# A change to a kernel

A Trainium2 kernel in Tile. Each change is traced through the code before it is run; then its result is given, and at the end why.

## The inputs

From the reference program:

~~~python
D_MODEL = 1024
BATCH = 1
SEQ = 512
DEPTH = 1
EPS = 1e-6
GLA_HEADS = 4
GLA_HDK = 48
GLA_HDV = 96
GLA_DK = GLA_HEADS * GLA_HDK
GLA_DV = GLA_HEADS * GLA_HDV
GLA_LR = 16
GLA_TAU = 16.0
GLA_CHUNK = 64
SB_HEADS = 6
SB_HD = 64
SB_W = SB_HEADS * SB_HD
SB_BLOCK = 128
POOL_WINDOWS = (2, 4, 8, 16)
POOL_GROUPS = 4
POOL_GC = 64
POOL_W = POOL_GROUPS * POOL_GC
POOL_MAX = 16
D_MIX = GLA_DV + SB_W + POOL_W
PROJ_SIZES = (GLA_DK, GLA_DK, GLA_DV, GLA_DV, GLA_LR, SB_W, SB_W, SB_W, POOL_W)
D_PROJ = GLA_DK * 2 + GLA_DV * 2 + GLA_LR + SB_W * 3 + POOL_W
MOE_GROUPS = 4
MOE_EPG = 8
N_EXPERTS = MOE_GROUPS * MOE_EPG
MOE_TOPK = 2
D_EXPERT = 256
PLE_DIM = 256
kernel_name = "hybrid_gla_stickbreak_pool_hmoe"
_drawn_inputs = setup_inputs
def setup_inputs(seed: int = 0) -> dict:
    key = jax.random.key(seed)
    ks = jax.random.split(key, 24)
    L, D = DEPTH, D_MODEL
    nrm = lambda k, shape, s: jax.random.normal(k, shape, jnp.float32) * s
    gain = lambda k, shape: 1.0 + 0.02 * jax.random.normal(k, shape, jnp.float32)
    return {
        "x": nrm(ks[0], (BATCH, SEQ, D), 1.0),
        "p": nrm(ks[1], (DEPTH, BATCH, SEQ, PLE_DIM), 1.0),
        "norm1_g": gain(ks[2], (L, D)),
        "w_in": nrm(ks[3], (L, D, D_PROJ), D ** -0.5),
        "gla_w_lr2": nrm(ks[4], (L, GLA_LR, GLA_DK), GLA_LR ** -0.5),
        "gla_b_lr": nrm(ks[5], (L, GLA_DK), 0.1),
        "gla_norm_g": gain(ks[6], (L, GLA_HDV)),
        "pool_w": nrm(ks[7], (L, POOL_GROUPS, POOL_GC, POOL_GC), POOL_GC ** -0.5),
        "pool_scale": gain(ks[8], (L, POOL_W)),
        "w_out": nrm(ks[9], (L, D_MIX, D), D_MIX ** -0.5),
        "norm2_g": gain(ks[10], (L, D)),
        "router_group_w": nrm(ks[11], (L, D, MOE_GROUPS), D ** -0.5),
        "router_group_b": nrm(ks[12], (L, MOE_GROUPS), 0.01),
        "router_exp_w": nrm(ks[13], (L, D, N_EXPERTS), D ** -0.5),
        "router_exp_b": nrm(ks[14], (L, N_EXPERTS), 0.01),
        "exp_w_gate": nrm(ks[15], (L, N_EXPERTS, D, D_EXPERT), D ** -0.5),
        "exp_w_up": nrm(ks[16], (L, N_EXPERTS, D, D_EXPERT), D ** -0.5),
        "exp_w_down": nrm(ks[17], (L, N_EXPERTS, D_EXPERT, D), D_EXPERT ** -0.5),
        "ple_norm_g": gain(ks[18], (L, D)),
        "ple_gate_w": nrm(ks[19], (L, D, D), D ** -0.5),
        "ple_gate_b": nrm(ks[20], (L, D), 0.01),
        "ple_proj_w": nrm(ks[21], (L, PLE_DIM, D), PLE_DIM ** -0.5),
        "final_norm_g": gain(ks[22], (D,)),
    }
def setup_inputs(seed=0):
    import zlib
    import numpy as np
    out = dict(_drawn_inputs(seed))
    spreads = {}
    factors = {'gla_norm_g': 14.157,
     'pool_scale': 11.63,
     'router_group_b': 8.0,
     'router_exp_b': 18.707,
     'ple_norm_g': 64.0,
     'ple_gate_b': 64.0,
     'final_norm_g': 8.01,
     'norm2_g': 4.388}
    for name, (base, spread) in spreads.items():
        noise = np.random.default_rng([zlib.crc32(name.encode()), seed]).standard_normal(out[name].shape)
        drawn = base * np.exp(spread * noise) if base else spread * noise
        out[name] = __import__('jax').numpy.asarray(drawn.astype(out[name].dtype))
    for name, factor in factors.items():
        out[name] = (out[name] * factor).astype(out[name].dtype)
    return out
~~~

## The kernel

This version passes the check below. Parts that the changes do not touch are left out, as marked.

~~~python
from contextlib import ExitStack, nullcontext
import concourse.bass as bass
import concourse.tile as tile
from concourse import mybir
from concourse._compat import with_exitstack
F32 = mybir.dt.float32
F32R = mybir.dt.float32r
BF = mybir.dt.bfloat16
I32 = mybir.dt.int32
U32 = mybir.dt.uint32
U8 = mybir.dt.uint8
AF = mybir.ActivationFunctionType
ALU = mybir.AluOpType
PSUM = bass.MemoryType.PSUM
P = 128
S = 512
D = 1024
NT = S // P
KC = D // P
EPS = 1e-6
# ... lines 21 to 39 stand in the diff
        i = self.n[use] = self.n.get(use, -1) + 1
        banks = self.USES[use]
        return self.pool.tile([P, 512], F32, name=name, tag=f"b{banks[i % len(banks)]}")
def rsqrt_cols(nc, pool, ms, n, tag, K):
    r = pool.tile([P, n], F32, name=tag, tag=tag, bufs=2)
    nc.gpsimd.tensor_tensor(r, ms, K["mhalf"][:, :n], ALU.pow)
    return r
# ... lines 47 to 49 left out
def out_proj(nc, K, mixh, mixl, hf, t, ks):
    p = K["ps"]("po", "pj")
    n = 0
    ts_, hs = slice(t * P, (t + 1) * P), slice(hf * 512, hf * 512 + 512)
# ... lines 54 to 62 left out
def mixers(ctx, tc, A, K, dbg):
    nc = tc.nc
    V, SC, PE, G = nc.vector, nc.scalar, nc.tensor, nc.gpsimd
    ident, mix, ps = K["ident"], K["mix"], K["ps"]
    sv = mix.tile([P, NT, 512], F32, name="sv", tag="m0")[:, :, :384]
    chunk = {}
    for i, js in ((3, (2, 3)), (1, (4, 5)), (2, (6, 7))):
# ... lines 70 to 75 left out
    pp = pctx.enter_context(tc.tile_pool(name="proj", bufs=1, side="left"))
# ... lines 77 to 93 left out
    sb = sbctx.enter_context(tc.tile_pool(name="sb", bufs=1, side="right"))
# ... lines 95 to 101 left out
    def pj():
        return ps("pj", "pj")
# ... lines 104 to 130 left out
        SC.activation(xh[k], xr[k], AF.Copy, scale=g1[:, k:k + 1])
# ... lines 132 to 149 left out
    ms = pp.tile([P, NT], F32, name="ms")
# ... lines 151 to 156 left out
        for _ in range(n):
            PE.matmul(p, z[:, :P], z, start=True, stop=True)
    def rms_cols():
        pm = ps("pm", "po")
# ... lines 161 to 165 left out
        pr = ps("pr", "po")
# ... lines 167 to 169 left out
    def proj_T(j, blocks, at={}):
# ... lines 171 to 179 left out
        def rest():
            for (_, out, scale), q in zip(blocks, p):
                if isinstance(out, list):
                    for i, o in enumerate(out):
                        V.tensor_tensor(o, q[64 * i:64 * i + 64], R[64 * i:64 * i + 64], ALU.mult)
                elif scale is None:
                    V.tensor_tensor(out, q, R, ALU.mult)
                else:
                    V.scalar_tensor_tensor(out, q, scale, R, ALU.mult, ALU.mult)
        return rest
    def proj_tok(j, out, at={}, lr=None):
        p = [pz() if j == 1 else pj() for _ in range(3)] + [ps("po", "po") if j == 6 else pz()]
# ... lines 192 to 261 left out
        po = ps("po", "po")
# ... lines 263 to 287 left out
        SC.activation(y, p, AF.Copy, scale=pcol[:, 2 + c:3 + c])
# ... lines 289 to 291 left out
        SC.activation(tmp, tmp, AF.Exp, scale=-1.0)
        SC.activation(tmp, tmp, AF.Ln, bias=1.0)
# ... lines 294 to 306 left out
    def qk(j, *which, at={}):
        src = [half("sq")[:, :S] for _ in which]
        out = proj_T(j, [(i, x, 0.125 if kind == "q" else None) for x, (i, kind, c) in zip(src, which)], at)
        def rest():
            out()
            for x, (i, kind, c) in zip(src, which):
                if c not in sqk:
                    sqk[c] = K["eu"].tile([P, 4, S], F32R, name="sqk", tag=f"u{4 + c}")
                for e in range(2):
                    own, other = slice(64 * e, 64 * e + 64), slice(64 - 64 * e, 128 - 64 * e)
                    if kind == "q":
                        q = sqk[c][:, e]
                        SC.activation(q[own], x[own], AF.Copy)
                        V.tensor_tensor(q[other], x[own], q[own].bitcast(F32), ALU.subtract)
                    else:
                        k = sqk[c][:, 2 + e]
                        SC.activation(k[own], x[own], AF.Copy)
                        SC.activation(k[other], x[own], AF.Copy)
                        V.tensor_tensor(skl[own, c], x[own], k[own].bitcast(F32), ALU.subtract)
        return rest
    with tc.manual_schedule(engines={mybir.EngineType.PE}):
        warm(9)
        rest = qk(0, (0, "q", 0), (1, "k", 0), (2, "q", 1), at={7: rms_cols})
# ... lines 330 to 346 left out
        for i, src in enumerate((x[48:64, 0], x[112:, 0], x[48:64, 1])):
# ... lines 348 to 358 left out
    K["wo"] = {}
    for k in WO_EARLY:
        w = K["wo"][k] = K["eu"].tile([P, 2, D], F32R, name="wo", tag=f"u{k}")
        for hf in range(2):
            raw = pp.tile([P, 2, 400], F32, name="wraw", tag="wraw", bufs=3).rearrange("p k n -> p (k n)")[:, :512]
            hs = slice(hf * 512, hf * 512 + 512)
            nc.sync.dma_start(raw, A["w_out"][k][:, hs])
# ... lines 366 to 372 stand in the diff
    parts = (step for t in range(NT) for hf in range(2) for step in out_proj(nc, K, mixh, mixl, hf, t, WO_EARLY))
    def fill(n):
        for _ in range(n):
            next(parts, None)
    gctx = ExitStack()
    gl = gctx.enter_context(tc.tile_pool(name="gl", bufs=1, side="right"))
    E1 = gl.tile([P, 2, S], F32, name="E1")
# ... lines 380 to 395 left out
    pe.enter_context(tc.manual_schedule(engines={mybir.EngineType.PE}))
# ... lines 397 to 469 left out
    def finish(t):
        p = ps("pt", "z")
        for c in range(3):
            PE.transpose(p[:, c * P:(c + 1) * P], o[:, t, c * P:(c + 1) * P], ident)
        pv = p[:, :384].rearrange("p (c n) -> p c n", c=3)
        ts_ = slice(t * P, (t + 1) * P)
        SC.activation(m[:, :, 0, ts_], pv[:, :2], AF.Copy)
        SC.activation(mixh[2][:, ts_], pv[:, 2], AF.Copy)
        V.tensor_tensor(m[:, :, 1, ts_], pv[:, :2], m[:, :, 0, ts_].bitcast(F32), ALU.subtract)
        V.tensor_tensor(mixl[2][:, ts_], pv[:, 2], mixh[2][:, ts_].bitcast(F32), ALU.subtract)
# ... lines 480 to 496 left out
def body(tc, A, out, dbg=None, stage=9):
    nc = tc.nc
    G = nc.gpsimd
    with ExitStack() as ctx:
        K = {}
        per = ctx.enter_context(tc.tile_pool(name="per", bufs=1, side="left"))
        K["mix"] = ctx.enter_context(tc.tile_pool(name="mix", bufs=1, side="right"))
        K["ident"] = per.tile([P, P], F32, name="ident")
        K["mhalf"] = per.tile([P, 16], F32, name="mhalf")
        G.memset(K["mhalf"], -0.5)
        K["eu"] = ctx.enter_context(tc.tile_pool(name="eu", bufs=1, side="left"))
        K["ps"] = Banks(ctx.enter_context(tc.tile_pool(name="ps", bufs=1, space=PSUM)))
# ... lines 509 to 512 left out
def ffn(ctx, tc, A, K, mixh, mixl, out, dbg, stage):
    nc = tc.nc
    V, SC, PE, G = nc.vector, nc.scalar, nc.tensor, nc.gpsimd
    AX = mybir.AxisListType.X
    ident, mix = K["ident"], K["mix"]
    dram = ctx.enter_context(tc.tile_pool(name="dram", bufs=1, space=bass.MemoryType.DRAM))
    ul = ctx.enter_context(tc.tile_pool(name="ul", bufs=1, side="left"))
    cw = ctx.enter_context(tc.tile_pool(name="cw", bufs=1, side="left"))
    mw = ctx.enter_context(tc.tile_pool(name="mw", bufs=1, side="left"))
    ur = ctx.enter_context(tc.tile_pool(name="ur", bufs=1, side="right"))
    h1 = K["h1"]
    ring = [(ul, f"u{i}") for i in range(3, NL)] + [(K["eu"], f"u{k}") for k in WO_EARLY]
# ... lines 525 to 528 left out
    slot_of = {}
    def unit(dt, shape, slot=None):
        slot = slot or ring.pop(0)
        u = slot[0].tile(shape, dt, name="unit", tag=slot[1])
        slot_of[id(u)] = slot, u
        return u
    def free(*us):
        ring.extend(slot_of[id(u)][0] for u in us)
    def big(n, dt=F32, shape=(P, D)):
        return mw.tile(list(shape), dt, name="big", tag=f"big{n}")
    def xt_half(hf, dt=F32):
        return mw.tile([P, 4, P], dt, name="xT", tag=f"xT{hf}")
    order = ExitStack()
    order.enter_context(tc.manual_schedule(engines={mybir.EngineType.SP}))
    g2c = cw.tile([P, KC], F32, name="g2c")
# ... lines 544 to 554 stand in the diff
        raws = [unit(F32, [P, 2, D], slot) for slot in raw_slots]
        for i, k in enumerate(WO_LATE):
            raw = raws[i // 2][:, i % 2]
            nc.sync.dma_start(raw, A["w_out"][k])
            wo[k] = unit(F32R, [P, 2, D], wo_slots[i])
            SC.activation(wo[k][:, 0], raw, AF.Copy)
            (V if i >= 2 else G).tensor_tensor(wo[k][:, 1], raw, wo[k][:, 0].bitcast(F32), ALU.subtract)
    def part(hf, t, ks):
        for _ in out_proj(nc, K, mixh, mixl, hf, t, ks):
            pass
    slab, loads = {}, []
    def load_units(m=96):
        while ring and m and len(slab) < 96:
            n, m = len(slab), m - 1
            n = n - n % 6 + (0, 3, 1, 4, 2, 5)[n % 6]
            slab[n] = unit(F32, [P, 2048])
            loads.append(nc.sync.dma_start(slab[n], A["w_exp"][n // 3, n % 3]).ins)
            if len(loads) > AHEAD:
                tc.add_manual_dep(loads[-1], loads[-1 - AHEAD].name,
                                  mybir.DependencyInfo(mybir.DependencyClass.Sync, mybir.DependencyReason.DATA))
    load_wo()
    load_units(6)
    nc.sync.dma_start(g2c, A["norm2_c"])
    nc.sync.dma_start(rw, A["router_w"])
# ... lines 579 to 587 stand in the diff
    nc.sync.dma_start(pW, A["ple_proj_w"])
    eo = [mix.tile([P, 2, D], F32, name="eo", tag=m) for m in ("m2", "m1")]
    def ple_steps():
        for j in range(8):
            t, hf = j // 2, j % 2
            p = ps("pe", "pe")
# ... lines 594 to 600 stand in the diff
        return [next(ple_left) for _ in range(n)][-1]
# ... lines 602 to 609 stand in the diff
    gp = mw.tile([P, NT, 8], F32, name="gp")
    V.memset(gp, -3.0e38)
    def small(name, n, dt=F32, bufs=2):
        return mw.tile([P, n], dt, name=name, tag=name, bufs=bufs)
    def zt(name):
        return ps(name, "z")
    rt_in = {}
    xg = []
    def route_in(t, hf):
        if hf == 0:
            rt_in[t] = small("ms2", 2), {}, ps("pl", "po")
        ms2, hT, pl = rt_in[t]
        hs = slice(hf * 512, hf * 512 + 512)
        p = zt("xt")
        for k in range(4):
            PE.transpose(p[:, k * P:(k + 1) * P], h1[t][:, (4 * hf + k) * P:(4 * hf + k + 1) * P], ident)
        hT[hf] = xt_half(hf)
# ... lines 627 to 632 stand in the diff
            PE.matmul(pl[:, :36], hT[hf][:, k % 4], rw[:, k], start=(k == 0), stop=(k == KC - 1))
    def route(t):
        (ms2, hT, pl), ms = rt_in[t], small("ms", 1)
        V.tensor_tensor(ms, ms2[:, 0:1], ms2[:, 1:2], ALU.add)
        V.tensor_scalar(ms, ms, 1.0 / D, EPS, ALU.mult, ALU.add)
        r = rsqrt_cols(nc, mw, ms, 1, "rs2", K)
        tn = xg[1] if t == NT - 1 else big(1)
        SC.activation(tn, h1[t], AF.Copy, scale=r)
        nc.sync.dma_start(tnd[t * P:(t + 1) * P, :], tn)
        yield
        lg = small("lg", 32)
        V.scalar_tensor_tensor(gp[:, t, :4], pl[:, :4], r, rb[:, :4], ALU.mult, ALU.add)
        V.scalar_tensor_tensor(lg, pl[:, 4:36], r, rb[:, 4:], ALU.mult, ALU.add)
        yield
        g8, gi = small("g8", 8, bufs=3), small("gi", 8, U32)
        V.max(g8, gp[:, t])
# ... lines 649 to 655 stand in the diff
        V.tensor_scalar(gf, gf, 8.0, None, ALU.mult)
        yield
        pr, ein = small("pr", 32), small("ein", 8)
        V.tensor_tensor(pr.rearrange("p (g e) -> p g e", g=4), lg.rearrange("p (g e) -> p g e", g=4),
                        oh[:, :, None].to_broadcast([P, 4, 8]), ALU.mult)
        yield
        V.tensor_reduce(ein, pr.rearrange("p (g e) -> p e g", g=4), AX, ALU.add)
# ... lines 663 to 665 left out
        yield
        V.max_index(ei, e8, ein)
        yield
        id2 = small("id2", 2, bufs=3)
        V.tensor_scalar(id2, ei[:, 0:2], gf, None, ALU.add)
        yield
# ... lines 672 to 685 stand in the diff
        ge = few[:, 4:]
        V.tensor_scalar(ngm, g8[:, 0:1], -1.0, None, ALU.mult)
        V.tensor_tensor(d, e8[:, 1:2], e8[:, 0:1], ALU.subtract)
        SC.activation(ge, gp[:, t, :4], AF.Exp, bias=ngm, accum_out=gsum)
        SC.activation(ed, d, AF.Exp)
        yield
        wk, den = small("wk", 2), small("den", 1)
# ... lines 693 to 706 left out
    def run(steps, n=99):
        for _ in range(n):
            if next(steps, 0) == 0:
                return False
        return True
    with tc.manual_schedule(engines={mybir.EngineType.PE}):
        for hf in range(2):
# ... lines 714 to 728 left out
        ring.append((mix, "m3"))
        logits(*halves[-3])
        route_in(*halves[-1])
    if dbg:
        for t in range(NT):
            dbg(f"h1{t}", h1[t])
        dbg("posA", posA.rearrange("p t e -> p (t e)"))
# ... lines 736 to 744 stand in the diff
    xTs = {}
    def slot_sums(i, c0, c1):
        p = ps("sl", "ht")
        for t in range(NT):
            PE.matmul(p[:, c0:c1], Dm[i][:, t].rearrange("p e s -> p (e s)"), Rt[:, t, i, c0:c1], start=(t == 0), stop=(t == NT - 1))
        V.tensor_copy(SL[:, i % 4, c0:c1], p[:, c0:c1])
    def one_hot(i, t):
        if t == 0:
# ... lines 753 to 774 stand in the diff
        for k in range(4):
            PE.transpose(p[:, k * P:(k + 1) * P], xg[i % 2][:, (4 * hf + k) * P:(4 * hf + k + 1) * P], ident)
        V.tensor_tensor(xTs[i, hf], p.rearrange("p (a b) -> p a b", a=4),
                        g2c[:, 4 * hf:4 * hf + 4, None].to_broadcast([P, 4, P]), ALU.mult)
    hid_, out_, DTs = {}, {}, {}
    def gate_up(i, between):
        w = [[slab[6 * i + 3 * e + j] for j in range(3)] for e in range(2)]
        gu = ps("gu", "gu")
        for k in range(KC):
            for e in range(2):
                PE.matmul(gu[64 * e:64 * e + 64], xTs[i, k // 4][:, k % 4, 64 * e:64 * e + 64], w[e][k // 4][:, 512 * (k % 4):512 * (k % 4) + 512],
                          start=(k == 0), stop=(k == KC - 1))
            if k < KC - 1:
                between(k)
        sg, hid = mw.tile([P, 256], F32, name="sg", tag="hidT"), cw.tile([P, 256], F32, name="hid", tag="rw")
        SC.activation(sg, gu[:, :256], AF.Silu)
# ... lines 791 to 804 stand in the diff
        hT = mw.tile([P, 2, P], F32, name="hidT", tag="hidT")
        for f in range(2):
            PE.transpose(pT[:, f], hid[:, f * P:(f + 1) * P], ident)
        SC.activation(hT, pT, AF.Copy)
        between(0)
        o = out_[i] = []
        for hf in range(2):
            dn = ps("dn", "dn")
            for f in range(2):
                for e in range(2):
                    PE.matmul(dn[64 * e:64 * e + 64], hT[:, f, 64 * e:64 * e + 64],
                              w[e][2][:, 1024 * f + 512 * hf:1024 * f + 512 * hf + 512],
                              start=(f == 0), stop=(f == 1))
# ... lines 818 to 851 stand in the diff
        steps = [route(t) for t in (NT - 2, NT - 1)]
        run(steps[0], 7)
        ple(PLE[0])
        logits(NT - 1, 0)
        ple(PLE[1])
        logits(NT - 1, 1)
# ... lines 858 to 883 left out
    for hf in range(2):
        gather_T(0, hf)
    done = ple(1)
    with tc.issue_after(done.ins):
        SC.preload_act_table_set("silu_and_others")
    free(pW)
# ... lines 890 to 1074 stand in the diff
    V.tensor_copy(on, po[:1, :1])
# ... lines 1076 to 1083 stand in the diff
                nc.sync.dma_start(w[j], A["w_exp"][bass.ds(e, 1), j].rearrange("o p n -> (o p) n"))
            oc = mw.tile([P, NT], F32, name="oc")
            nc.sync.dma_start(oc, ocd[bass.ds(e, 1)].rearrange("o p n -> (o p) n"))
            for t in range(NT):
                xr = big(0)
                nc.sync.dma_start(xr, tnd[t * P:(t + 1) * P, :])
                xT = [xt_half(hf) for hf in range(2)]
                for hf in range(2):
                    p = ps("xt", "xt")
# ... lines 1093 to 1096 left out
                gu = ps("gu", "gu")
                for k in range(KC):
                    PE.matmul(gu, xT[k // 4][:, k % 4], w[k // 4][:, 512 * (k % 4):512 * (k % 4) + 512], start=(k == 0), stop=(k == KC - 1))
                sg, hid = mw.tile([P, 256], F32, name="sg", tag="hidT"), cw.tile([P, 256], F32, name="hid", tag="rw")
                SC.activation(sg, gu[:, :256], AF.Silu)
                V.scalar_tensor_tensor(hid, sg, oc[:, t:t + 1], gu[:, 256:], ALU.mult, ALU.mult)
                pT = ps("ht", "ht")[:, :256].rearrange("p (f n) -> p f n", f=2)
                hT = mw.tile([P, 2, P], F32, name="hidT", tag="hidT")
                for f in range(2):
                    PE.transpose(pT[:, f], hid[:, f * P:(f + 1) * P], ident)
                SC.activation(hT, pT, AF.Copy)
                for hf in range(2):
                    dn = ps("dn", "dn")
# ... lines 1110 to 1121 stand in the diff
    g = {k: np.asarray(v) for k, v in inp.items()}
    d = {}
    x = g["x"].reshape(S, D)
    d["x"] = x
    d["xT"] = np.ascontiguousarray(x.T.reshape(KC, P, S))
    cols = lambda v: np.ascontiguousarray(v.reshape(-1, P).T)
    d["norm1_g"] = cols(g["norm1_g"])
# ... lines 1129 to 1134 left out
    gq, gk, gvw, gow, glr, sq, sk, svw, pu = parts
# ... lines 1136 to 1157 left out
    gain = np.where(np.arange(P) % 64 < 48, 48 ** -0.5, 0.0)
# ... lines 1159 to 1163 left out
    same = (i[:, None] // 64) == (i[None, :] // 64)
    below, chunk = i[:, None] <= i[None, :], same / 16.0
    d["triangles"] = np.concatenate([-(i[:, None] >= i[None, :]).astype(f), (chunk * below).astype(f)], 1)
    d["mask"] = (i[:, None] % 64 <= i[None, :64]).astype(f)
    d["w_out"] = g["w_out"][0].reshape(KC, P, D)
    d["norm2_c"] = cols(g["norm2_g"])
    rw = np.concatenate([g["router_group_w"][0], g["router_exp_w"][0]], 1)
    d["router_w"] = np.ascontiguousarray(rw.reshape(KC, P, 36).transpose(1, 0, 2))
    d["router_b"] = np.concatenate([g["router_group_b"][0], g["router_exp_b"][0]])
    cm = np.ones((P, 3, P), f)
# ... lines 1174 to 1186 stand in the diff
    d["ple_gate_b"] = g["ple_gate_b"][0]
    d["ple_norm_c"] = cols(g["ple_norm_g"])
    d["final_norm_g"] = g["final_norm_g"]
    ex = np.empty((32, 3, P, 4, 512), f)
    for n, o in (("exp_w_gate", 0), ("exp_w_up", 256)):
        ex[:, :2, :, :, o:o + 256] = g[n][0].reshape(32, 2, 4, P, 256).transpose(0, 1, 3, 2, 4)
    ex[:, 2] = g["exp_w_down"][0].reshape(32, 2, P, D).transpose(0, 2, 1, 3).reshape(32, P, 4, 512)
# ... lines 1194 to 1199 left out
def kernel(**inputs):
# ... lines 1201 to 1205 left out
    arrays, A = {}, {}
    for n, a in packed.items():
        a = np.ascontiguousarray(a)
        arrays[f"in_{n}_dram"] = a
        A[n] = nc.dram_tensor(f"in_{n}_dram", a.shape, mybir.dt.from_np(a.dtype), kind="ExternalInput").ap()
# ... lines 1211 to 1215 left out
~~~

## The check

Each version is built for the chip and then run in the instruction-level simulator with its race detector on. The run must end, and the outputs must be finite and agree with the reference within bounds. A version can fail by a data race, a semaphore race, a deadlock, NaN or inf, wrong values, a read of memory that it has not written, or a refusal by the build. The simulator fills memory that was never written with NaN and refuses most reads of bytes that still belong to an earlier tile. Tile gives a tile its slot at its first write; tiles of one tag take their slots in the order in which the code first writes them, while other ready work may be reordered; a deadlock over slots is found when the kernel is built.

## Change 1, to the kernel above

~~~diff
--- before.py
+++ after.py
@@ -21,19 +21,18 @@
 NWP = 5
 WO_EARLY = (4, 5, 6, 7)
 WO_LATE = (3, 0, 1, 2)
-ON_POOL = (0, 3, 7)
 W_IN = (384, 400, 384, 384, 256, 384, 384)
 FILL = (8, 3, 0, 1, 0, 1, 0, 1, 0, 1, 1, 1, 4, 2, 2, 2, 9)
 PLE = (2, 1, 2, 3, 1, 2)
 AHEAD = 3
-NR, NL = 4, 9
+NR, NL = 1, 9
 CAP = 64
+CAPG = 160
 def bcast(ap, parts=P):
     return bass.AP(tensor=ap.tensor, offset=ap.offset, ap=[[0, parts]] + [list(a) for a in ap.ap])
 class Banks:
-    USES = {"pj": (0, 1, 2), "z": (3, 4, 5, 6), "po": (7,),
-            "pe": (0, 1, 2), "gu": (0, 1), "dn": (2, 3), "sc": (4, 5), "s4": (4, 5, 2, 3), "pg": (0, 1, 2, 3),
-            "xt": (6,), "ht": (7,)}
+    USES = {"pj": (0, 1, 2), "z": (3, 4, 5, 6), "po": (7,), "pe": (0, 1, 2), "gu": (0,), "pg": (1,), "dn": (2, 3),
+            "sc": (4, 5), "s4": (4, 5), "pt": (1, 0, 2), "xt": (6,), "ht": (7,)}
     def __init__(self, pool):
         self.pool, self.n = pool, {}
     def __call__(self, name, use):
@@ -366,7 +365,7 @@
             split(nc, w[:, 0, hs], w[:, 1, hs], raw)
     sbctx.close()
     pctx.close()
-    hp = ctx.enter_context(tc.tile_pool(name="hp", bufs=1, side="left"))
+    hp = K["hp"] = ctx.enter_context(tc.tile_pool(name="hp", bufs=1, side="left"))
     h1 = K["h1"] = [hp.tile([P, D], F32, name=f"h1_{t}") for t in range(NT)]
     for t in range(NT):
         nc.sync.dma_start(h1[t], A["x"][t * P:(t + 1) * P, :])
@@ -544,11 +543,12 @@
     rw = cw.tile([P, KC, 36], F32, name="rw", tag="rw")
     rb = mw.tile([P, 36], F32, name="rb")
     cm = cw.tile([P, 3, P], BF, name="cm")
-    io = cw.tile([P, 104], F32, name="io")
+    io = cw.tile([P, 361], F32, name="io")
     g3c = cw.tile([P, KC], F32, name="g3c")
-    stri, ones, identb = cm[:, 0], cm[:, 1], cm[:, 2]
-    iota32, iota64 = io[:, 0:32], io[:, 32:96]
-    cmf = cw.tile([P, 384], F32, name="cmf", tag="cmf")
+    stri, ones = cm[:, 0], cm[:, 1]
+    iota32, iota64, iotag = io[:, 0:32], io[:, 32:96], io[:, 104:360]
+    cmf = cw.tile([P, 416], F32, name="cmf", tag="cmf")[:, :384]
+    quads = cw.tile([P, P], F32, name="quads")
     ps = K["ps"]
     wo = K["wo"]
     def load_wo():
@@ -579,9 +579,11 @@
     nc.sync.dma_start(cmf, A["count_m"])
     nc.sync.dma_start(io, A["iotas"])
     nc.sync.dma_start(g3c, A["ple_norm_c"])
+    nc.sync.dma_start(quads, A["quads"])
     load_units(3)
     nc.sync.dma_start(rb, bcast(A["router_b"]))
     load_units(2)
+    hd, eod = dram.tile([S, D], F32, name="hd"), dram.tile([S, D], F32, name="eod")
     pT = big(0)
     nc.sync.dma_start(pT, A["pT"])
     pW = unit(F32, [P, 2, D])
@@ -594,7 +596,9 @@
             for k in range(2):
                 PE.matmul(p, pT[:, k * S + t * P:k * S + (t + 1) * P], pW[:, k, hf * 512:hf * 512 + 512], start=(k == 0), stop=(k == 1))
                 if k:
-                    e = SC.activation(eo[t // 2][:, t % 2, hf * 512:hf * 512 + 512], p, AF.Copy)
+                    e = SC.activation(eo[t // 2][:, t % 2, hf * 512:hf * 512 + 512], p, AF.Copy, scale=0.5)
+                    if hf:
+                        nc.scalar.dma_start(eod[t * P:(t + 1) * P, :], eo[t // 2][:, t % 2])
                 yield e if k else None
     ple_left = ple_steps()
     def ple(n):
@@ -602,8 +606,9 @@
     V.tensor_copy(cm.rearrange("p a b -> p (a b)"), cmf)
     V.tensor_tensor(rw, rw, g2c[:, :, None].to_broadcast([P, KC, 36]), ALU.mult)
     tnd = dram.tile([S, D], F32, name="tnd")
-    Ab = mw.tile([P, NT, 32], BF, name="Ab")
-    pr_ = cw.tile([P, 384], F32, name="pr", tag="cmf")
+    Ab = mw.tile([P, NT, 36], BF, name="Ab")
+    GS = mw.tile([P, NT, 4], F32, name="GS")
+    pr_ = cw.tile([P, 416], F32, name="pr", tag="cmf")
     posA = pr_[:, :128].rearrange("p (t e) -> p t e", t=NT)
     Rt = pr_[:, 128:].bitcast(BF).rearrange("p (t i c) -> p t i c", t=NT, i=16)
     V.tensor_copy(Rt[:, :, :, 6:8], io[:, 96:104].rearrange("p (t o c) -> p t o c", t=NT, o=1).to_broadcast([P, NT, 16, 2]))
@@ -627,6 +632,8 @@
         SC.activation(hT[hf].rearrange("p k n -> p (k n)"), p, AF.Copy)
         junk = mw.tile([P, 512], BF, name="junk", tag="hidT")
         SC.activation(junk, h1[t][:, hs], AF.Square, accum_out=ms2[:, hf:hf + 1])
+        if hf:
+            nc.scalar.dma_start(hd[t * P:(t + 1) * P, :], h1[t])
     def logits(t, hf):
         ms2, hT, pl = rt_in[t]
         for k in range(4 * hf, 4 * hf + 4):
@@ -649,7 +656,7 @@
         yield
         V.max_index(gi, g8, gp[:, t])
         yield
-        gf, oh = small("gf", 1), small("oh4", 4)
+        gf, oh = small("gf", 1), Ab[:, t, 32:36]
         V.tensor_copy(gf, gi[:, 0:1])
         yield
         V.tensor_scalar(oh, iota32[:, :4], gf, None, ALU.is_equal)
@@ -672,14 +679,17 @@
         c0 = small("c0", 32, bufs=3)
         V.tensor_scalar(c0, iota32, id2[:, 0:1], None, ALU.is_equal)
         yield
-        V.scalar_tensor_tensor(Ab[:, t], iota32, id2[:, 1:2], c0, ALU.is_equal, ALU.add)
+        V.scalar_tensor_tensor(Ab[:, t, :32], iota32, id2[:, 1:2], c0, ALU.is_equal, ALU.add)
         chosen[t] = g8, e8, id2, c0
     def position(t):
-        pp = zt("pp")
+        pp, gk, lm = zt("pp"), small("gk", 1), small("lim", 1)
         for j in range(t):
-            PE.matmul(pp[:, :32], ones, Ab[:, j], start=(j == 0), stop=False)
-        PE.matmul(pp[:, :32], stri, Ab[:, t], start=(t == 0), stop=True)
-        V.scalar_tensor_tensor(posA[:, t], Ab[:, t], -1024.0, pp[:, :32], ALU.mult, ALU.add)
+            PE.matmul(pp[:, :36], ones, Ab[:, j], start=(j == 0), stop=False)
+        PE.matmul(pp[:, :36], stri, Ab[:, t], start=(t == 0), stop=True)
+        V.scalar_tensor_tensor(GS[:, t], pp[:, 32:36], 1.0, Ab[:, t, 32:36], ALU.add, ALU.mult, accum_out=gk)
+        V.tensor_scalar(lm, gk, CAPG + 0.5, -1024.0, ALU.is_lt, ALU.mult)
+        V.scalar_tensor_tensor(posA[:, t], Ab[:, t, :32], lm, pp[:, :32], ALU.mult, ALU.add)
+        V.tensor_copy(Rt[:, t, :, 8:9], gk[:, :, None].to_broadcast([P, 16, 1]))
     def weights(t, g8, e8, id2, c0):
         few = small("few", 8, bufs=3)
         ngm, d, ed, gsum = (few[:, i:i + 1] for i in range(4))
@@ -736,9 +746,10 @@
     if stage < 2:
         return
     Dm = {}
-    SL = mw.tile([P, 4, 8], F32, name="SL")
+    SL = mw.tile([P, 4, 9], F32, name="SL")
     wsl = mw.tile([P, 16], F32, name="wsl")
     idx = mw.tile([P, 16], I32, name="idx")
+    idg = mw.tile([P, 4, 2], I32, name="idg")
     xg2 = mix.tile([P, 2, D], F32, name="xg", tag="m0")
     xg += [xg2[:, 0], xg2[:, 1]]
     G.memset(xg[0], 0.0)
@@ -753,22 +764,50 @@
             Dm[i] = mw.tile([P, NT, 2, 64], BF, name="Dm", tag="Dm")
         V.tensor_tensor(Dm[i][:, t], iota64[:, None, :].to_broadcast([P, 2, 64]),
                         posA[:, t, 2 * i:2 * i + 2, None].to_broadcast([P, 2, 64]), ALU.is_equal)
+    def gather(out, src, at, n):
+        G.indirect_dma_start(out=out, out_offset=None, in_=src, in_offset=bass.IndirectOffsetOnAxis(ap=at, axis=0),
+                             bounds_check=n - 1, oob_is_err=False)
     def fetch(i):
-        slot_sums(i, 6 if i < 2 else 0, 8)
+        slot_sums(i, 6 if i < 2 else 0, 9)
         V.scalar_tensor_tensor(idx[:, i:i + 1], SL[:, i % 4, 6:7], 1024.0, SL[:, i % 4, 7:8], ALU.add, ALU.add)
-        G.indirect_dma_start(out=xg[i % 2], out_offset=None, in_=tnd,
-                             in_offset=bass.IndirectOffsetOnAxis(ap=idx[:, i:i + 1], axis=0),
-                             bounds_check=S - 1, oob_is_err=False)
+        gather(xg[i % 2], tnd, idx[:, i:i + 1], S)
     def slots_of(i):
         for t in range(NT):
             one_hot(i, t)
         fetch(i)
     def slot_weights(i):
         if i < 2:
+            for t in range(NT):
+                one_hot(i, t)
             slot_sums(i, 0, 6)
         for e in range(2):
             r = slice(64 * e, 64 * e + 64)
             V.tensor_reduce(wsl[r, i:i + 1], SL[r, i % 4, :6].rearrange("p (c e) -> p e c", e=2)[:, e], AX, ALU.add)
+    quarter = lambda a: a.rearrange("s (q n) -> (s q) n", q=4)
+    grp = {}
+    def group(g):
+        p = ps("sg", "ht")
+        for t in range(NT):
+            Dg = mw.tile([P, 256], BF, name="Dg", tag="Dg", bufs=2)
+            V.tensor_scalar(Dg, iotag, GS[:, t, g:g + 1], None, ALU.is_equal)
+            for c in range(2):
+                PE.matmul(p[:, 2 * c:2 * c + 2], Dg[:, P * c:P * c + P], Rt[:, t, 0, 6:8], start=(t == 0 and c == 0),
+                          stop=(t == NT - 1), skip_group_check=True)
+        no, sg = small("no", 2), small("sg", 4)
+        V.tensor_copy(sg, p[:, :4])
+        s2 = sg.rearrange("p (c k) -> p c k", k=2)
+        V.scalar_tensor_tensor(no, s2[:, :, 0], 1024.0, s2[:, :, 1], ALU.add, ALU.add)
+        V.tensor_copy(idg[:, g, 0:1], no[:, 0:1])
+        V.scalar_tensor_tensor(idg[:, g, 1:2], no[:, 1:2], 4.0, io[:, 360:361], ALU.mult, ALU.add)
+        hg, eg = (K["hp"].tile([P, D], F32, name=n, tag=f"h1_{j + g % 2}") for n, j in (("hg", 0), ("eg", 2)))
+        hx, ex = (mw.tile([P, 256], F32, name=n, tag=n, bufs=2) for n in ("hx", "ex"))
+        for x in ((hg, eg, hx, ex) if g < 2 else ()):
+            G.memset(x, 0.0)
+        gather(hg, hd, idg[:, g, 0:1], S)
+        gather(hx, quarter(hd), idg[:, g, 1:2], 4 * S)
+        gather(eg, eod, idg[:, g, 0:1], S)
+        gather(ex, quarter(eod), idg[:, g, 1:2], 4 * S)
+        grp[g] = hg, eg, hx, ex
     def gather_T(i, hf):
         xTs[i, hf] = xt_half(hf)
         p = ps("xt", "dn" if hf else "xt")
@@ -791,14 +830,9 @@
         V.scalar_tensor_tensor(hid, sg, wsl[:, i:i + 1], gu[:, 256:], ALU.mult, ALU.mult)
         hid_[i] = w, hid
         between(KC - 1)
-    def onehot_T(i):
-        pD = ps("pD", "xt").bitcast(BF)[:, :512].rearrange("p (t n) -> p t n", t=NT)
-        for t in range(NT):
-            PE.transpose(pD[:, t], Dm[i][:, t].rearrange("p e s -> p (e s)"), identb)
-        def rest():
-            DTs[i] = mw.tile([P, NT, P], F32R, name="DT", tag="DT") if i < 15 else xt_half(0, F32R)
-            SC.activation(DTs[i], pD, AF.Copy)
-        return rest
+    def places(i):
+        DTs[i] = mw.tile([P, CAPG], F32R, name="DT", tag="DT", bufs=2)
+        V.tensor_scalar(DTs[i], iotag[:, :CAPG], SL[:, i % 4, 8:9], None, ALU.is_equal)
     def down(i, between=lambda n: None):
         w, hid = hid_[i]
         pT = ps("ht", "ht")[:, :256].rearrange("p (f n) -> p f n", f=2)
@@ -818,34 +852,126 @@
             o2 = big(hf, F32R, (P, 2, 512))
             oh, ol = o2[:, 0], o2[:, 1]
             SC.activation(oh, dn, AF.Copy)
-            if hf:
-                between(2)
             V.tensor_tensor(ol, dn, oh.bitcast(F32), ALU.subtract)
             o.append((oh, ol))
-            if not hf:
-                between(1)
-    def scatter(i, j, use="sc"):
-        DT, o, t, hf = DTs[i], out_[i], j // 2, j % 2
-        sc = ps("sc", use)
+    def scatter(i, hf):
+        sc = ps("sc", "sc")
         for q in range(2):
-            PE.matmul(sc, DT[:, t], o[hf][q], start=(q == 0), stop=(q == 1))
-        y = h1[t][:, 512 * hf:512 * hf + 512]
-        return lambda: V.tensor_tensor(y, y, sc, ALU.add)
-    gr, gw = [], {}
-    def gate_load():
+            PE.matmul(sc, DTs[i][:, :P], out_[i][hf][q], start=(q == 0), stop=(q == 1))
+        y = grp[i // 4][0][:, 512 * hf:512 * hf + 512]
+        V.tensor_tensor(y, y, sc, ALU.add)
+    def scatter_x(i):
+        sc = ps("sc", "sc")[:, :256]
+        for n in range(2):
+            for q in range(4):
+                PE.matmul(sc[32 * q:32 * q + 32], DTs[i][:, P:], out_[i][q // 2][n][:, 256 * (q % 2):256 * (q % 2) + 256],
+                          start=(n == 0), stop=(n == 1))
+        y = grp[i // 4][2]
+        V.tensor_tensor(y, y, sc, ALU.add)
+    gr, rows = [], []
+    def load_last():
         for j in range(4):
             gr.append(unit(F32, [P, 2, D]))
             nc.sync.dma_start(gr[j], A["ple_gate_w"][:, 2 * j:2 * j + 2])
-    def gate_hi(k):
-        w = gw[k] = unit(F32R, [P, 2, D], gw_slots[k])
-        SC.activation(w[:, 0], gr[k // 2][:, k % 2], AF.Copy, scale=g3c[:, k:k + 1])
-    def gate_lo(k):
-        w, raw, g = gw[k], gr[k // 2][:, k % 2], g3c[:, k:k + 1]
-        if k in ON_POOL:
-            G.tensor_tensor(raw, raw, g.to_broadcast([P, D]), ALU.mult)
-            G.tensor_tensor(w[:, 1], raw, w[:, 0].bitcast(F32), ALU.subtract)
+        rows.append(unit(F32, [P, 2, D]))
+        nc.sync.dma_start(rows[0][:, 0], bcast(A["ple_gate_b"]))
+        nc.sync.dma_start(rows[0][:, 1], bcast(A["final_norm_g"]))
+        rows.append(mw.tile([P, 2, 256], F32, name="rowsx"))
+        nc.sync.dma_start(rows[1], A["rows_x"].rearrange("p (a n) -> p a n", a=2))
+    def mean_sq(ms, m):
+        if ms is None:
+            ms = small("ms", 1)
+            V.tensor_scalar(ms, m, 1.0 / D, EPS, ALU.mult, ALU.add)
         else:
-            V.scalar_tensor_tensor(w[:, 1], raw, g, w[:, 0].bitcast(F32), ALU.mult, ALU.subtract)
+            V.scalar_tensor_tensor(ms, m, 1.0 / D, ms, ALU.mult, ALU.add)
+        return ms
+    def junk(n):
+        return mw.tile([P, 512], BF, name="junk", tag="junk")[:, :n]
+    def mix_in(p, r, b, e, h, o, gain, m):
+        n = p.shape[-1]
+        g = mw.tile([P, 512], F32, name="gt", tag="gt", bufs=2)[:, :n]
+        V.scalar_tensor_tensor(g, p, r, b, ALU.mult, ALU.add)
+        SC.activation(g, g, AF.Tanh, scale=0.5)
+        V.scalar_tensor_tensor(g, g, 1.0, e, ALU.add, ALU.mult)
+        V.tensor_tensor(g, g, h, ALU.add)
+        SC.activation(junk(n), g, AF.Square, accum_out=m)
+        V.tensor_tensor(o, g, gain, ALU.mult)
+    def turn(h, hT, hf, use="xt"):
+        p = ps("xt", use)
+        for k in range(4):
+            PE.transpose(p[:, k * P:(k + 1) * P], h[:, (4 * hf + k) * P:(4 * hf + k + 1) * P], ident)
+        V.tensor_tensor(hT[:, 4 * hf:4 * hf + 4], p.rearrange("p (a b) -> p a b", a=4),
+                        g3c[:, 4 * hf:4 * hf + 4, None].to_broadcast([P, 4, P]), ALU.mult)
+    def rms(h):
+        m2 = small("pm", 2)
+        for hf in range(2):
+            SC.activation(junk(512), h[:, hf * 512:hf * 512 + 512], AF.Square, accum_out=m2[:, hf:hf + 1])
+        return rsqrt_cols(nc, mw, mean_sq(mean_sq(None, m2[:, 0:1]), m2[:, 1:2]), 1, "rsp", K)
+    def rms_x(m, tag):
+        p = ps("qs", "ht")[:, :1]
+        PE.matmul(p, quads, m, start=True, stop=True)
+        return rsqrt_cols(nc, mw, mean_sq(None, p), 1, tag, K)
+    def finish(h, e, store, pieces=((0, 0, 512), (1, 0, 512)), use="pg", other=None):
+        hT = mw.tile([P, KC, P], F32, name="hT", tag="hT")
+        ot = mw.tile([P, D], F32, name="ot", tag="ot")
+        m, ms = small("lm", 4), None
+        for hf in range(2):
+            turn(h, hT, hf)
+            yield
+        r = rms(h)
+        for j, (hf, c, n) in enumerate(pieces):
+            if j == 1 and other:
+                yield from other
+            hs = slice(hf * 512 + c, hf * 512 + c + n)
+            p = ps("pg", use)[:, :n]
+            for k in range(KC):
+                PE.matmul(p, hT[:, k], gr[k // 2][:, k % 2, hs], start=(k == 0), stop=(k == KC - 1))
+                if k < KC - 1:
+                    yield
+            mix_in(p, r, rows[0][:, 0, hs], e[:, hs], h[:, hs], ot[:, hs], rows[0][:, 1, hs], m[:, j:j + 1])
+            ms = mean_sq(ms, m[:, j:j + 1])
+            if j < len(pieces) - 1:
+                yield
+        r = rsqrt_cols(nc, mw, ms, 1, "rsl", K)
+        SC.activation(ot[:, :512], ot[:, :512], AF.Copy, scale=r)
+        V.tensor_scalar(ot[:, 512:], ot[:, 512:], r, None, ALU.mult)
+        store(ot)
+        yield
+    def scattered(dst, at, n):
+        def store(o):
+            G.indirect_dma_start(out=dst, out_offset=bass.IndirectOffsetOnAxis(ap=at, axis=0), in_=o, in_offset=None,
+                                 bounds_check=n - 1, oob_is_err=False)
+        return store
+    def finish_x(h, e, store, use="pg"):
+        hT = mw.tile([P, 2, P], F32, name="hTx", tag="hTx")
+        m = small("lmx", 2)
+        p = ps("xt", "xt")[:, :256].rearrange("p (c n) -> p c n", c=2)
+        for c in range(2):
+            PE.transpose(p[:, c], h[:, c * P:(c + 1) * P], ident)
+        V.tensor_tensor(hT.rearrange("p c (q r) -> p c q r", q=4), p.rearrange("p c (q r) -> p c q r", q=4),
+                        g3c.rearrange("p (q c) -> p c q", c=2)[:, :, :, None].to_broadcast([P, 2, 4, 32]), ALU.mult)
+        SC.activation(junk(256), h, AF.Square, accum_out=m[:, 0:1])
+        yield
+        r = rms_x(m[:, 0:1], "rspx")
+        p = ps("pgx", use)[:, :256]
+        for q in range(4):
+            for c in range(2):
+                k = 2 * q + c
+                for w in range(4):
+                    PE.matmul(p[32 * w:32 * w + 32], hT[:, c, 32 * q:32 * q + 32], gr[k // 2][:, k % 2, 256 * w:256 * w + 256],
+                              start=(k == 0), stop=(k == KC - 1))
+            if q < 3:
+                yield
+        o = mw.tile([P, 256], F32, name="ox", tag="ox")
+        mix_in(p, r, rows[1][:, 0], e, h, o, rows[1][:, 1], m[:, 1:2])
+        yield
+        r = rms_x(m[:, 1:2], "rslx")
+        V.tensor_scalar(o, o, r, None, ALU.mult)
+        store(o)
+    def last(g, **how):
+        hg, eg, hx, ex = grp[g]
+        x = finish_x(hx, ex, scattered(quarter(out), idg[:, g, 1:2], 4 * S), how.get("use", "pg"))
+        return finish(hg, eg, scattered(out, idg[:, g, 0:1], S), other=x, **how)
     order.enter_context(tc.manual_schedule(engines={mybir.EngineType.PE}))
     with tc.manual_schedule(engines={mybir.EngineType.DVE}):
         position(1)
@@ -890,185 +1016,58 @@
     hold = dram.tile([1, 1], I32, name="hold")
     nc.sync.dma_start(hold, idx[:1, 1:2])
     load_units()
+    ending = iter(())
     def between(i):
         def go(k):
-            if i > 0 and k in (3, 5, 7):
-                scatter(i - 1, k - 3)()
-                scatter(i - 1, k - 2)()
+            if i > 0 and k == 3:
+                scatter(i - 1, 0)
+                scatter(i - 1, 1)
+            if i > 0 and k == 5:
+                scatter_x(i - 1)
             if k == (0 if i else 3) and i + 2 < 16:
                 slots_of(i + 2)
             if k == 4:
-                for t in range(NT):
-                    one_hot(i, t)
+                places(i)
             if k == (2 if i > 1 else 6):
                 slot_weights(i)
             if k == 5 and i + 1 < 16:
                 gather_T(i + 1, 0)
+            if k == 6 and (i == 0 or i % 4 == 3) and i < 15:
+                group((i + 1) // 4)
+            if k == 7:
+                if i + 1 < 16:
+                    gather_T(i + 1, 1)
+                run(ending, 3)
         return go
-    def behind(i):
-        rest = []
-        def go(n):
-            if n == 0:
-                rest.append(onehot_T(i))
-            if n < 2 and i > 0:
-                scatter(i - 1, 6 + n)()
-            if n == (0 if i == 15 else 1):
-                rest[0]()
-        return go
-    ends = ExitStack()
     for i in range(16):
-        if i == 15:
-            ends.enter_context(tc.manual_schedule(engines={mybir.EngineType.Activation, mybir.EngineType.DVE}))
         gate_up(i, between(i))
         free(*(slab[6 * i + n] for n in (0, 3, 1, 4)))
+        load_units(0 if i == 1 else 96)
+        down(i, lambda n: run(ending, 3))
+        free(slab[6 * i + 2], slab[6 * i + 5])
+        if i == 0:
+            ring += [(mix, "m1"), (mix, "m2")]
+        if i == 1:
+            load_last()
         load_units()
-        if i < 15:
-            gather_T(i + 1, 1)
-            down(i, behind(i))
-        free(slab[6 * i + 2], slab[6 * i + 5])
-        load_units()
-        if i == 14:
-            gate_load()
-            rows = mix.tile([P, 2, D], F32, name="rows", tag="m0")
-            nc.sync.dma_start(rows[:, 0], bcast(A["ple_gate_b"]))
-            nc.sync.dma_start(rows[:, 1], bcast(A["final_norm_g"]))
-    ring += [slot_of[id(u)][0] for u in gr]
-    gw_slots, tT_slots, ov_slots = ring[:KC], ring[KC + 1:KC + 1 + NT], ring[KC + 1 + NT:KC + NT + 4]
-    junk = unit(F32, [P, 2, 512], ring[KC])
-    h3s = unit(F32, [P, 4, 512], ring[KC + NT + 4])
-    def mean_sq(ms, m):
-        if ms is None:
-            ms = small("ms", 1)
-            V.tensor_scalar(ms, m, 1.0 / D, EPS, ALU.mult, ALU.add)
-        else:
-            V.scalar_tensor_tensor(ms, m, 1.0 / D, ms, ALU.mult, ALU.add)
-        return ms
-    hT, rh = {}, {}
-    def turn(t, hf):
-        if hf == 0:
-            hT[t] = unit(F32R, [P, 2, D], tT_slots[t])
-        p = ps("xt", "xt" if hf else "ht")
-        for k in range(4):
-            PE.transpose(p[:, k * P:(k + 1) * P], h1[t][:, (4 * hf + k) * P:(4 * hf + k + 1) * P], ident)
-        hs = slice(hf * 512, hf * 512 + 512)
-        SC.activation(hT[t][:, 0, hs], p, AF.Copy)
-        return lambda: V.tensor_tensor(hT[t][:, 1, hs], p, hT[t][:, 0, hs].bitcast(F32), ALU.subtract)
-    def rms(t):
-        m2 = small("pm", 2)
-        for hf in range(2):
-            SC.activation(junk[:, hf], h1[t][:, hf * 512:hf * 512 + 512], AF.Square, accum_out=m2[:, hf:hf + 1])
-        ms = mean_sq(mean_sq(None, m2[:, 0:1]), m2[:, 1:2])
-        rh[t] = rsqrt_cols(nc, mw, ms, 1, "rsp", K)
-    def prep(t):
-        for hf in range(2):
-            turn(t, hf)()
-        rms(t)
-    def gate(t, p, k, hs, ab, start, stop):
-        ks = slice(k * P, k * P + P)
-        for n, (a, b) in enumerate(ab):
-            PE.matmul(p, hT[t][:, a, ks], gw[k][:, b, hs], start=start and n == 0, stop=stop and n == len(ab) - 1)
-    def finish(t, pieces, first=lambda j, p, hs: None):
-        m, ms, ot = small("lm", 4), None, big(t % 2)
-        h3 = [h3s[:, 2 * (t % 2) + hf] for hf in range(2)]
-        for j, (hf, c, n, p) in enumerate(pieces):
-            hs = slice(hf * 512 + c, hf * 512 + c + n)
-            first(j, p, hs)
-            g = h3[hf][:, c:c + n]
-            V.scalar_tensor_tensor(g, p, rh[t], rows[:, 0, hs], ALU.mult, ALU.add)
-            SC.activation(g, g, AF.Sigmoid)
-            V.tensor_tensor(g, g, eo[t // 2][:, t % 2, hs], ALU.mult)
-            V.tensor_tensor(g, g, h1[t][:, hs], ALU.add)
-            SC.activation(junk[:, hf, c:c + n], g, AF.Square, accum_out=m[:, j:j + 1])
-            V.tensor_tensor(ot[:, hs], g, rows[:, 1, hs], ALU.mult)
-            ms = mean_sq(ms, m[:, j:j + 1])
-        r = rsqrt_cols(nc, mw, ms, 1, "rsl", K)
-        SC.activation(ot[:, :512], ot[:, :512], AF.Copy, scale=r)
-        nc.scalar.dma_start(out[t * P:(t + 1) * P, :512], ot[:, :512])
-        V.tensor_scalar(ot[:, 512:], ot[:, 512:], r, None, ALU.mult)
-        nc.sync.dma_start(out[t * P:(t + 1) * P, 512:], ot[:, 512:])
-    def last(t, at={}):
-        def products(j, p, hs):
-            for k in range(KC):
-                at.get((j, k), int)()
-                gate(t, p, k, hs, ((0, 0), (0, 1), (1, 0)), k == 0, k == KC - 1)
-        pieces = [(0, 0, 512), (1, 0, 512)] if t < NT - 1 else [(0, 0, 512), (1, 0, 256), (1, 256, 256)]
-        finish(t, [(hf, c, n, ps("pg", "pg")[:, :n]) for hf, c, n in pieces], products)
-    def tail(t0):
-        for t in range(t0, NT):
-            last(t, {(0, 4): lambda: prep(t + 1)} if t + 1 < NT else {})
-    def sums(*js):
-        for j in js:
-            scatter(15, j, "s4")()
-    def behind_hid(n):
-        behind(15)(n)
-        if n == 1:
-            gate_hi(0)
-            gate_lo(0)
-        if n == 2:
-            sums(0)
-    pg = [ps("pg", "pg") for _ in range(2)]
-    def gate_0(k, ab):
-        for hf in range(2):
-            gate(0, pg[hf], k, slice(hf * 512, hf * 512 + 512), ab, k == 0 and ab[0] == (0, 0), k == KC - 1 and ab[0] == (0, 1))
-    def early(*ks):
-        for k in ks:
-            gate_0(k, ((0, 0), (1, 0)))
-    down(15, behind_hid)
-    sums(2)
-    add = scatter(15, 4, "s4")
-    gate_hi(1)
-    lo = [turn(0, 0)]
-    sums(1)
-    lo[0]()
-    add()
-    sums(6, 3)
-    gate_hi(2)
-    lo.append(turn(0, 1))
-    early(0)
-    gate_lo(1)
-    lo[1]()
-    gate_hi(3)
-    gate_lo(3)
-    early(1)
-    sums(5)
-    gate_hi(4)
-    gate_lo(2)
-    early(2)
-    gate_lo(4)
-    early(3)
-    gate_hi(5)
-    sums(7)
-    gate_hi(6)
-    gate_lo(5)
-    early(4, 5)
-    gate_hi(7)
-    gate_lo(6)
-    gate_lo(7)
-    rms(0)
-    early(6)
-    lo = [turn(1, hf) for hf in range(2)]
-    early(7)
-    for f in lo:
-        f()
-    rms(1)
-    for k in range(KC):
-        gate_0(k, ((0, 1),))
-    SC.preload_act_table_set("sigmoid_and_others")
-    finish(0, [(hf, 0, 512, pg[hf]) for hf in range(2)])
-    ends.close()
-    if dbg:
-        for t in range(NT):
-            dbg(f"h2{t}", h1[t])
-    tail(1)
+        if i % 4 == 3 and i < 15:
+            run(ending)
+            ending = last(i // 4)
+    for hf in range(2):
+        scatter(15, hf)
+    scatter_x(15)
+    run(last(3, use="pt", pieces=((0, 0, 512), (1, 0, 256), (1, 256, 256))))
     order.close()
-    cws = mw.tile([P, NT, 32], F32, name="cws", tag="DT")
+    ov_slots = ring[:4]
+    cws = mw.tile([P, NT, 32], F32, name="cws", tag="xT0")
     cwe = cws.rearrange("p t (i e) -> p t i e", e=2)
     V.tensor_tensor(cwe, Rt[:, :, :, 0:2], Rt[:, :, :, 2:4], ALU.add)
     V.tensor_tensor(cwe, cwe, Rt[:, :, :, 4:6], ALU.add)
-    V.scalar_tensor_tensor(cws, posA, CAP - 1024.0, cws, ALU.is_ge, ALU.mult)
+    cwo = mw.tile([P, NT, 32], F32, name="cwo", tag="xT1")
+    V.scalar_tensor_tensor(cwo, posA, CAP - 1024.0, cws, ALU.is_ge, ALU.mult)
     om, on = mw.tile([P, 1], BF, name="om"), mw.tile([1, 1], I32, name="on")
     omx = small("omx", 1)
-    V.tensor_reduce(omx, cws, mybir.AxisListType.XY, ALU.max)
+    V.tensor_reduce(omx, cwo, mybir.AxisListType.XY, ALU.max)
     V.tensor_scalar(om, omx, 0.0, None, ALU.is_gt)
     po = ps("pov", "xt")
     PE.matmul(po[:1, :1], om, ones[:, :1], start=True, stop=True)
@@ -1076,8 +1075,10 @@
     n_over = nc.values_load(on[0:1, 0:1], min_val=0, max_val=P)
     def overflow():
         ocd = dram.tile([32, P, NT], F32, name="ocd")
+        acc = [K["hp"].tile([P, D], F32, name="acc", tag=f"h1_{t}") for t in range(NT)]
         for t in range(NT):
             nc.sync.dma_start(ocd.rearrange("e p t -> p e t")[:, :, t], cws[:, t])
+            nc.sync.dma_start(acc[t], hd[t * P:(t + 1) * P, :])
         with tc.For_i(0, 32, 1) as e:
             w = [unit(F32, [P, 2048], ov_slots[j]) for j in range(3)]
             for j in range(3):
@@ -1110,12 +1111,15 @@
                     for f in range(2):
                         PE.matmul(dn, hT[:, f], w[2][:, 1024 * f + 512 * hf:1024 * f + 512 * hf + 512],
                                   start=(f == 0), stop=(f == 1))
-                    y = h1[t][:, 512 * hf:512 * hf + 512]
+                    y = acc[t][:, 512 * hf:512 * hf + 512]
                     V.tensor_tensor(y, y, dn, ALU.add)
+        for t in range(NT):
+            ts_ = slice(t * P, t * P + P)
+            et = unit(F32, [P, D], ov_slots[3])
+            nc.sync.dma_start(et, eod[ts_, :])
+            run(finish(acc[t], et, lambda o: nc.sync.dma_start(out[ts_, :], o)))
     with tc.If(n_over > 0):
         overflow()
-        prep(0)
-        tail(0)
 def pack(inp):
     import numpy as np
     f = np.float32
@@ -1174,13 +1178,19 @@
     cm[:, 0] = i[:, None] < i[None, :]
     cm[:, 2] = np.eye(P)
     d["count_m"] = cm.reshape(P, 384)
-    io = np.zeros((P, 104), f)
+    io = np.zeros((P, 361), f)
+    io[:, 104:232] = np.arange(1, 129)
+    io[:, 232:360] = np.tile(np.arange(129, 161), 4)
+    io[:, 360] = i // 32
     io[:, :32] = np.arange(32)
     io[:, 32:96] = np.where(np.arange(64) < CAP, np.arange(64) - 1024, 9999)
     for t in range(NT):
         io[:, 96 + 2 * t] = i
         io[:, 97 + 2 * t] = 128 * t - 1024
     d["iotas"] = io
+    d["quads"] = (i[:, None] % 32 == i[None, :] % 32).astype(f)
+    four = lambda v: np.repeat(v.reshape(4, 256), 32, 0)
+    d["rows_x"] = np.concatenate([four(g["ple_gate_b"][0]), four(g["final_norm_g"])], 1)
     d["pT"] = np.ascontiguousarray(g["p"][0, 0].T.reshape(2, P, S).transpose(1, 0, 2)).reshape(P, 2 * S)
     d["ple_proj_w"] = np.ascontiguousarray(g["ple_proj_w"][0].reshape(2, P, D).transpose(1, 0, 2))
     d["ple_gate_w"] = np.ascontiguousarray(g["ple_gate_w"][0].reshape(KC, P, D).transpose(1, 0, 2))
~~~

### Trace

1. Hunks in order.
- Constants: `NR` 4→1, `CAPG = 160`, and bank uses `gu` (0,), `pg` (1,), `pt` (1,0,2).
- `hp` is exported as `K["hp"]`, `io` widens to 361, `cmf`/`pr` widen to 416, and `quads` is new.
- DRAM tiles `hd` and `eod` hold h1 and half of the PLE embedding.
- `Ab` gains 4 group columns, and `GS` holds group ranks.
- `position` adds a rank column to `Rt` and a limit on `posA`.
- `gather`, `group`, `places`, `scatter` and `scatter_x` replace the transposed one-hot and the h1 update.
- `load_last`, `mix_in`, `finish`, `finish_x` and `last` replace the old tail.
- The loop runs `ending` between expert pairs. Overflow rebuilds `acc` from `hd`. `pack` adds `quads` and `rows_x`.

2. Do the widths fit? `Rt` is 416 − 128 = 288 fp32 = 576 bf16, which is 4·16·9, so `c` becomes 9 and column 8 exists. `SL` has 9 columns. `cmf` and `pr_` have equal size under one tag. `io[:, 104:360]` is 256 wide and column 360 exists. The shapes agree.

3. Are the ranks right? `pp[:, 32:36]` is the count of earlier tokens. `(pp + 1) * oh` gives a 1-based rank in the own group and 0 elsewhere, and `gk` is its sum. `gk` goes into bf16 `Rt`, exact up to 256. Above 160, `lm` is 0, so `posA = pp >= 0` matches no `iota64` value, which all lie near −1024 or at 9999. Such a token also satisfies `posA >= CAP - 1024`, so `cwo` sees it and the overflow branch runs. Ranks that round are never used.

4. Group indices. In `group`, rank s is matched by `iotag`: 1..128 for `c=0`, and 129..160 repeated four times for `c=1`. The two accumulations share bank 7, and only `t == 0 and c == 0` has `start`. By the Trainium skill's PSUM page, a later first matmul on disjoint columns finds clear bits and overwrites, so this is one of its permitted idioms. A filled slot gives i + 128t, and an empty one gives 1024, which exceeds S−1 = 511. The quarter index is 4·token + p//32, or at least 4096 when empty, against the bound 2047. Empty slots are skipped, since `oob_is_err=False`.

5. Scatter. `places(i)` compares ranks with `SL[:, i % 4, 8:9]`, and empty slots hold 0 and match nothing. At i=1, k=3, `scatter(0)` adds to `grp[0][0]`, which `group(0)` created at i=0, k=6. At i=8, `scatter(7)` uses `grp[1]`. Group 2 is created at i=7, and its first scatter comes at i=9.

6. Is `scatter_x` legal? It writes `sc[32*q:32*q+32]` with an F32R stationary operand of 32 columns. The TensorE page admits output start partitions 0/32/64/96, and different quadrants clear separately. The PSUM page remarks that float32r matmuls force `col_grp=0xf`, yet it also says the touched quadrants follow the written ones. Whether a float32r column tile is refused, the Trainium skill does not say. This stays a residual risk.

7. Timing of `ending`. `finish` yields 2 for the turns, 7 + 1 for piece 0, 5 from `finish_x`, 7 for piece 1 and 1 at the end: 23. From i=4 each pair runs 3 at k=7 and 3 in `down`. By i=7, k=6 this is 18, so `group(2)` asks for tag `h1_0` while group 0's last `mix_in` still stands later in the code. Does this deadlock? The remaining reads of the old `hg` need PE gate products and Pool's rsqrt, and neither needs the new gather. Pool is not under manual order, so the gather can be scheduled after the release. PE first needs the new `hg` through the bank of `scatter(8)` at i=9. No cycle appears. Group 2's ending gets 18 + 6 = 24 calls, enough.

8. Slots. After i=1 the six freed units leave at least 5 for `load_last`, because `load_units(0 ...)` holds back the first four. `m1` and `m2` join the ring once `eo` has only its store to `eod` as a reader. Space: three 8 KiB slots go, and the new tiles (`hT`, `ot`, `gt` and smaller ones) come to less. The full total cannot be formed from the printed lines.

9. What do unfilled rows of `hg`, `eg`, `hx` and `ex` hold? The code clears them only here: `for x in ((hg, eg, hx, ex) if g < 2 else ()): G.memset(x, 0.0)`. For g=0 and 1 every byte is written first.

For g=2, `K["hp"].tile(... tag="h1_0")` and `mw.tile(... tag="hx", bufs=2)` are new tile objects in the slots of group 0. The first write is `gather(...)`, which writes only rows whose index is in bounds.

Does a gather fill all rows? Capacity is 4·160 = 640 against 512 tokens. Mean occupancy is 128, so `hx` (ranks 129..160) is usually partly or wholly empty. Groups 2 and 3 would both have to hold 160 or more to be full.

10. Are those unwritten rows read? `finish_x` does `PE.transpose(p[:, c], h[:, c * P:(c + 1) * P], ident)` over all 128 partitions of `hx`, `scatter_x` does `V.tensor_tensor(y, y, sc, ALU.add)` over all of `y`, and `turn` reads all of `hg`. The first is `scatter(8)`/`scatter_x(8)` at i=9. Those rows hold group 0's old values. They are finite, and their results would be skipped by the final scatter, so values do not suffer. But if those bytes still count as an earlier tile's, the stated check refuses most such reads. By contrast, `xg[0]` is cleared by `G.memset(xg[0], 0.0)` and stays part of one tile for all pairs, so its skipped rows always belong to it.

11. Remaining places. `mix_in` uses 0.5(1 + tanh(x/2)) with `eo` scaled by 0.5, which equals the sigmoid form. In `finish_x`, chunk k = 2q + c matches `g3c` and `gr`. `quads` sums the four quarter rows. `hd` and `eod` are pool tiles, so their loads follow their stores. Overflow uses the uncut `cws` with `acc` from `hd`, consistent with recomputing all rows.

12. Weighing. Arithmetic, banks and ordering close. The float32r column tile is an open but unproved refusal. The strongest finding is step 9: in groups 2 and 3, reused slots keep rows that no instruction writes before whole-tile reads. It holds on every schedule, provided the simulator counts ownership by rows actually written rather than by the gather's full output pattern. The forecast is a refused stale read, first met when pair 8's result is added at i=9.

Verdict before the run: it reads memory that it has not written, or goes out of bounds (chance of passing: 40 in 100).

### Result

The version deadlocked.

~~~text
DeadlockException: Deadlock detected!
Tile unit_5282 (needed by I-5283, InstDMACopy from kernel.py::1119) is waiting for a slot of tag 'u3' of pool 'ul' (bufs=1); all of that tag's slots are held by unit_5213.
Tile xT_5047 (needed by I-5025, BassTileLoopBlock from kernel.py::1082) is waiting for a slot of tag 'xT0' of pool 'mw' (bufs=1); all of that tag's slots are held by cws_4984.
If the tiles on a line above must be live at the same time, raise bufs= for their tag or give some of them another tag.
  line 1222, in kernel: with tile.TileContext(nc, schedule_with_timeline_sim=True) as tc:
~~~

## Trying a fix

The second line of the message is the root. `cws_4984`, first written before `tc.If`, holds the only slot of tag `xT0`; `overflow()` reads it in the four stores to `ocd`. The `For_i` block I-5025 wants `xT_5047` from `xt_half(0)`, the same tag. An `If` is scheduled as one unit, so the outer `cws` is likely released only after it, while the loop inside needs its slot first. The first line follows: `unit_5213` is likely `et` for t=0, whose readers need `acc` after the loop, so `unit_5282` waits for `u3`. The change moved `cws` from `DT` to `xT0`. It needs a tag unused inside the branch: `DT` has 2 slots of 640 bytes against its 512. `cwo` in `xT1` is read only before the `If` and may stay.

~~~diff
--- before.py
+++ after.py
@@ -1060,5 +1060,5 @@
     order.close()
     ov_slots = ring[:4]
-    cws = mw.tile([P, NT, 32], F32, name="cws", tag="xT0")
+    cws = mw.tile([P, NT, 32], F32, name="cws", tag="DT", bufs=2)
     cwe = cws.rearrange("p t (i e) -> p t i e", e=2)
     V.tensor_tensor(cwe, Rt[:, :, :, 0:2], Rt[:, :, :, 2:4], ALU.add)
~~~

After pair 15, both `DT` tiles lose their readers, and `overflow()` asks for no tile of that tag, so `cws` may live through the branch while `xT0` is free for the loop. `DT` already has 640 bytes per slot, so no space is added. The main risk is a fault hidden by the build: groups 2 and 3 read whole tiles whose empty rows the gathers skip, which the simulator may refuse. Chance of passing: 66 in 100.

The patched version was refused by the build.

~~~text
DOES NOT COMPILE: (Matmult: I-2804)Source Kernel "kernel:"File "kernel.py",line 867 [INTERNAL_ERROR] [NCC_IXCG864] ISA check failed
 6# 0x000055DB0B46959B in bin/walrus_driver
[cut]
~~~

### A second try, on top of the first

The slot deadlock is gone: the build now reaches code generation, which it had hidden. Line 867, counted from the hunk that starts at 852, is the `PE.matmul` of `scatter_x`. The change gave it a 32-column stationary `DTs[i][:, P:]` and outputs at partitions 0, 32, 64, 96, in float32r. Step 6 left this open: the Trainium skill's PSUM page says float32r matmuls force `col_grp=0xf`, so the mask likely contradicts a 32-partition column tile and the ISA check fails. `gate_up` shows column tiles in F32. Reading both operands as F32 keeps values and layout; `scatter` fills 128 partitions and may stay float32r, and `finish_x` is already F32. Separately, step 9's unwritten rows in groups 2 and 3 may come next, so the `g < 2` limit goes.

~~~diff
--- before.py
+++ after.py
@@ -802,5 +802,5 @@
         hg, eg = (K["hp"].tile([P, D], F32, name=n, tag=f"h1_{j + g % 2}") for n, j in (("hg", 0), ("eg", 2)))
         hx, ex = (mw.tile([P, 256], F32, name=n, tag=n, bufs=2) for n in ("hx", "ex"))
-        for x in ((hg, eg, hx, ex) if g < 2 else ()):
+        for x in (hg, eg, hx, ex):
             G.memset(x, 0.0)
         gather(hg, hd, idg[:, g, 0:1], S)
@@ -865,5 +865,6 @@
         for n in range(2):
             for q in range(4):
-                PE.matmul(sc[32 * q:32 * q + 32], DTs[i][:, P:], out_[i][q // 2][n][:, 256 * (q % 2):256 * (q % 2) + 256],
+                PE.matmul(sc[32 * q:32 * q + 32], DTs[i][:, P:].bitcast(F32),
+                          out_[i][q // 2][n][:, 256 * (q % 2):256 * (q % 2) + 256].bitcast(F32),
                           start=(n == 0), stop=(n == 1))
         y = grp[i // 4][2]
~~~

In `scatter_x` an F32 column tile carries no forced full mask, and one-hot entries times the high and low halves still sum to the same result. The clears give every row of the new tiles an owner; they wait for the same slots as the gathers on the same engine, so they add no new cycle. Open risks are the 32-column F32 tiles here and in `finish_x`, which the build has not yet been shown to accept, and a race or value fault not reached so far. Chance of passing: 72 in 100.

The patched version passed the check.

The run confirms that the three edits together pass; the patched version was not run on a chip. The patch cures both faults: `cws` leaves the loop's tag, and `scatter_x` reads F32. It gives up float32r there and adds clears for groups 2 and 3. A tag of its own for `cws` would also end the slot wait, if 512 bytes more per partition are free, which the printed lines do not show.

## Why change 1 failed

The deciding rule is that a slot held by an outer tile with a reader inside the If is not free for a loop in that If. The message fits it by naming the holder and the waiting loop, and the run with `cws` moved got past slot allocation; no printed line of the code states it. Before the change `cws` had `DT`, which the printed overflow code never takes.

The second fault was a refusal in code generation. The rule that the runs bear out is narrow: this build refused the float32r product into 32-partition column tiles, and accepted the same product with both operands read as F32. The Trainium skill's PSUM page, by which float32r matmuls force `col_grp=0xf`, makes a conflict with the column tile the likely reason, but the error text names only a failed ISA check. Before the change no such product stood in the replaced lines: `scatter` wrote all 128 partitions, and `gate_up` uses column tiles in F32.

On a chip. The build stops while the instructions are being ordered, so no program exists and nothing reaches a chip.

The trace in hindsight. Step 11 stopped short. Its words "Overflow uses the uncut `cws` with `acc` from `hd`, consistent with recomputing all rows" hold, but they test values and no slots. Step 7 checked slot waits only for `h1_0`, and nothing in the trace asks who else takes `xT0`. The diff's move of `cws` from `tag="DT"` to `tag="xT0"`, read beside `tag=f"xT{hf}"`, shows the sharing.

Step 6 named the second fault as a residual risk, and the first try's run bore it out with a refusal at `scatter_x`. Step 12 then ranked it below the unwritten rows.

Step 12's forecast of a refused stale read was not what happened: the build stopped over slots before anything was simulated, and its claim that ordering closes is false. The patched version cleared the skipped rows of steps 9 and 10 in the same run that first reached the simulator. Step 10 itself noted that their results are skipped by the final scatter.

The recounts in steps 2 and 7 hold: 288 fp32 make 576 bf16, and `finish` with `finish_x` yields 23 times against 24 calls.

To carry over. When a tile first written before a `tc.If` and read inside it gets a new tag, count its slot as taken for the loops inside that If, and check that the tag's `bufs` leaves them enough slots; with `bufs=1` it leaves none. When a matmul writes a narrow column tile, check its operand dtype as well as its start partition: here float32r was refused and F32 was accepted.
